# A change to a kernel

A Trainium2 kernel in raw Bass. Each change is traced through the code before it is run; then its result is given, and at the end why.

## The inputs

From the reference program:

~~~python
D_MODEL = 1024
BATCH = 1
SEQ = 128
DEPTH = 2
DEC_BATCH = 1
DEC_SEQ = 128
PAST_LEN = 128
GRID_W = 64
N_MIXERS = 2
EPS = 1e-6
D_RNN = 1280
LRU_BLOCKS = 16
LRU_BLOCK = D_RNN // LRU_BLOCKS
CONV_W = 4
CONV_LEFT = 2
LRU_C = 8.0
N_HEADS = 8
HEAD_DIM = 64
V_DIM = 2 * HEAD_DIM
QK_W = N_HEADS * 2 * HEAD_DIM
ROPE_PAIRS = HEAD_DIM // 4
ROPE_THETA = 10000.0
Q_BLOCK = 128
N_EXPERTS = 64
N_GROUPS = 8
TOPK_GROUPS = 4
TOP_K = 8
D_EXPERT = 256
D_SHARED = 256
ROUTED_SCALE = 2.5
kernel_name = 'hybrid_rglru_diffattn_moe_diffusion_step'
_drawn_inputs = setup_inputs
def setup_inputs(seed: int = 0) -> dict:
    key = jax.random.key(seed)
    ks = jax.random.split(key, 32)
    n_lru = (DEPTH + N_MIXERS - 1) // N_MIXERS
    n_attn = DEPTH // N_MIXERS
    D = D_MODEL
    def nrm(k, shape, scale):
        return jax.random.normal(k, shape, jnp.float32) * scale
    u = jax.random.uniform(ks[15], (n_lru, 2, D_RNN), jnp.float32, 0.9, 0.999)
    return {
        'x_prompt': nrm(ks[0], (BATCH, SEQ, D), 1.0),
        'x_sample': nrm(ks[1], (DEC_BATCH, DEC_SEQ, D), 1.0),
        'c': nrm(ks[2], (DEC_BATCH, D), 1.0),
        'state_lru': nrm(ks[3], (DEC_BATCH, n_lru, 2, D_RNN), 0.5),
        'cache_k': nrm(ks[4], (DEC_BATCH, n_attn, PAST_LEN, N_HEADS, 2 * HEAD_DIM), 1.0),
        'cache_v': nrm(ks[5], (DEC_BATCH, n_attn, PAST_LEN, N_HEADS, V_DIM), 1.0),
        'c_ctx': nrm(ks[6], (D,), 1.0),
        'mod_w': nrm(ks[7], (DEPTH, D, 6 * D), 0.5 * D ** -0.5),
        'mod_b': nrm(ks[8], (DEPTH, 6 * D), 0.02),
        'norm_g': 1.0 + nrm(ks[9], (DEPTH, 4, D), 0.05),
        'lru_w_in': nrm(ks[10], (n_lru, D, 2 * D_RNN), D ** -0.5),
        'lru_conv_w': nrm(ks[11], (n_lru, CONV_W, D_RNN), CONV_W ** -0.5),
        'lru_conv_b': nrm(ks[12], (n_lru, D_RNN), 0.02),
        'lru_gate_w': nrm(ks[13], (n_lru, 2, 2, LRU_BLOCKS, LRU_BLOCK, LRU_BLOCK), LRU_BLOCK ** -0.5),
        'lru_gate_b': nrm(ks[14], (n_lru, 2, 2, D_RNN), 0.1),
        'lru_lambda': jnp.log(u) - jnp.log1p(-u),
        'lru_w_out': nrm(ks[16], (n_lru, D_RNN, D), D_RNN ** -0.5),
        'attn_w_qkv': nrm(ks[17], (n_attn, D, 3 * QK_W), D ** -0.5),
        'attn_lambda': nrm(ks[18], (n_attn, 4, HEAD_DIM), 0.1),
        'attn_subln': 1.0 + nrm(ks[19], (n_attn, V_DIM), 0.05),
        'attn_w_o': nrm(ks[20], (n_attn, N_HEADS * V_DIM, D), (N_HEADS * V_DIM) ** -0.5),
        'moe_router': nrm(ks[21], (DEPTH, D, N_EXPERTS), D ** -0.5),
        'moe_router_bias': nrm(ks[22], (DEPTH, N_EXPERTS), 0.01),
        'moe_w_gate': nrm(ks[23], (DEPTH, N_EXPERTS, D, D_EXPERT), D ** -0.5),
        'moe_w_up': nrm(ks[24], (DEPTH, N_EXPERTS, D, D_EXPERT), D ** -0.5),
        'moe_w_down': nrm(ks[25], (DEPTH, N_EXPERTS, D_EXPERT, D), D_EXPERT ** -0.5),
        'shared_w_gate': nrm(ks[26], (DEPTH, D, D_SHARED), D ** -0.5),
        'shared_w_up': nrm(ks[27], (DEPTH, D, D_SHARED), D ** -0.5),
        'shared_w_down': nrm(ks[28], (DEPTH, D_SHARED, D), D_SHARED ** -0.5),
    }
def setup_inputs(seed=0):
    import zlib
    import numpy as np
    out = dict(_drawn_inputs(seed))
    spreads = {}
    factors = {}
    for name, (base, spread) in spreads.items():
        noise = np.random.default_rng([zlib.crc32(name.encode()), seed]).standard_normal(out[name].shape)
        drawn = base * np.exp(spread * noise) if base else spread * noise
        out[name] = __import__('jax').numpy.asarray(drawn.astype(out[name].dtype))
    for name, factor in factors.items():
        out[name] = (out[name] * factor).astype(out[name].dtype)
    return out
~~~

## The kernel

This version passes the check below. Parts that the changes do not touch are left out, as marked.

~~~python
import math
from collections import namedtuple
from contextlib import ExitStack
import numpy as np
import concourse.bass as bass
from concourse import mybir
F32 = mybir.dt.float32
I32 = mybir.dt.int32
U32 = mybir.dt.uint32
ALU = mybir.AluOpType
ACT = mybir.ActivationFunctionType
AX = mybir.AxisListType.X
P = 128
NS = 2
T = NS * P
D = 1024
KD = D // P
R = 1280
KR = R // P
BLK = 80
HALF = 640
H = 8
HD = 64
E = 64
# ... lines 25 to 34 left out
LAM0 = 0.8 - 0.6 * math.exp(-0.3)
# ... lines 36 to 42 stand in the diff
N_QKV, N_WO = 92, 98
G_START = [0, 0, 128, 256, 384]
G_END = [256, 384, 512, 640, 640]
G_OFF = [0, 256, 640, 1024, 1408]
# ... lines 47 to 53 stand in the diff
    c[:, C_TRI:C_TRI + P] = np.triu(np.ones((P, P)))
    c[:, C_ONE:C_ONE + P] = 1.0
# ... lines 56 to 61 stand in the diff
    ar = (t // 64).astype(np.float32)[:, None] * freqs
    ac = (t % 64).astype(np.float32)[:, None] * freqs
    c[:, C_COS:C_COS + HD] = np.concatenate([np.cos(ar), np.cos(ar), np.cos(ac), np.cos(ac)], 1)
# ... lines 65 to 83 stand in the diff
PAIR_SEMAPHORES = """
# ... lines 85 to 90 left out
        self.eng, self.sem, self.n = eng, sem, 0
    def keep(self, ins):
        ins.then_inc(self.sem, 1)
        self.n += 1
    def settle(self):
        self.eng.wait_ge(self.sem, self.n)
# ... lines 97 to 99 left out
def trunk(nc, a, outs):
    y_prompt, y_sample, new_state, new_k, new_v = outs
    ctx = ExitStack()
    with ctx:
        def sb(name, shape, dt=F32):
            return ctx.enter_context(nc.sbuf_tensor(name, shape, dt))
# ... lines 106 to 108 left out
            *[sem[f"x{L}_{n}"] for n in ["loaded"] + PAIR_SEMAPHORES]) for L in (0, 1)]
        ring = sb("ring", [P, RING, SLOT])
        con = sb("con", [P, C_N])
        x = sb("x", [P, NS, D])
        hT = sb("hT", [P, KD, T])
        ggb = sb("ggb", [P, NS, D])
        diag = sb("diag", [P, 16, P])
# ... lines 116 to 122 stand in the diff
        stat = sb("stat", [P, 4, NS])
        bias = sb("bias", [P, 2, E])
        lamrow = sb("lamrow", [P, 4, HD])
        lam = sb("lam", [P, 8])
        W = sb("W", [P, 15440])
        PS = ctx.enter_context(nc.psum_tensor("PS", [P, 8, 512], F32))
        ident, tri, ones = con[:, C_ID:C_ID + P], con[:, C_TRI:C_TRI + P], con[:, C_ONE:C_ONE + P]
        iota, ecol, epsc = con[:, C_IOTA:C_IOTA + 64], con[:, C_E:C_E + 1], con[:, C_EPS:C_EPS + 1]
# ... lines 131 to 145 left out
        gel, xc = c(KR, T), c(KR, T)
# ... lines 147 to 152 stand in the diff
        hl = sb("hl", [P, 2, KR])
# ... lines 154 to 156 left out
        S = [c(NS, P), c(NS, P)]
# ... lines 158 to 160 left out
        scores, sel, masked, rep, mask, comb, pp = (c(NS, E) for _ in range(7))
# ... lines 162 to 172 left out
        qkv = c(3, NS, D)
        kv_c = c(2, D)
# ... lines 175 to 182 stand in the diff
        ROW_SOURCES = [
# ... lines 184 to 201 left out
        neglam = vecs[:, 2, 90:110]
# ... lines 203 to 208 stand in the diff
                cols, hs = slice(half * 512, (half + 1) * 512), slice(half * 4, half * 4 + 4)
# ... lines 210 to 212 left out
        def slot(n):
# ... lines 214 to 219 stand in the diff
            v = ap.unsqueeze(axis)
# ... lines 221 to 223 left out
        def ring_view(n, k, width):
            return slot(n)[:, 0:k * width].rearrange("p (k n) -> p k n", k=k)
        block = ctx.enter_context(nc.Block())
        @block.sync
        def _(eng):
            def load_rows(n, src, k, width):
                v = ring_view(n, k, width)
                done = sem[f"slot{n % RING}_loaded"]
                if k == 2:
                    pieces = [(slice(0, 1), slice(0, width)), (slice(1, 2), slice(0, width // 2)),
                              (slice(1, 2), slice(width // 2, width))]
                else:
                    cut = {8: (0, 3, 6, 8), 5: (0, 2, 4, 5)}[k]
                    pieces = [(slice(p, q), slice(0, width)) for p, q in zip(cut, cut[1:])]
                for rows_, cols in pieces:
                    eng.dma_start(v[:, rows_, cols], src[:, rows_, cols]).then_inc(done, 16)
# ... lines 240 to 268 left out
            def extra_loads(L):
# ... lines 270 to 273 left out
                with eng.Fori(0, XITEMS // 2) as i:
                    with eng.If(i * 2 < count):
                        eng.wait_ge(xs.s_ready, i + 1)
                        for q in range(2):
# ... lines 278 to 292 stand in the diff
                          [:, 5 * j:5 * j + 5, :], 5, D)
# ... lines 294 to 318 left out
        @block.gpsimd
# ... lines 320 to 326 stand in the diff
                store = store.rearrange("p (h n) -> p h n", h=2)
                src = a["lru_gate_w"][0, d, g].rearrange("(h b) i j -> b i h j", h=2)
                for b in range(8):
                    r = b * BLK
                    while r < (b + 1) * BLK:
                        k = r // P
                        end = min((k + 1) * P, (b + 1) * BLK)
# ... lines 334 to 348 left out
        def _(eng):
            def mm(out, lhsT, rhs, first, last):
                return eng.matmul(out, lhsT, rhs, start=first, stop=last, skip_group_check=True)
            def norm_in(n):
                for b in range(4):
                    st, half = divmod(b, 2)
                    eng.wait_ge(s.xn_ready, 2 * n + st + 1)
                    for i in range(4):
                        k = half * 4 + i
                        ins = eng.transpose(PS[:, 4 + b, i * P:(i + 1) * P],
                                            junk2[:, st, k * P:(k + 1) * P], ident)
                    ins.then_inc(s.xT_turned, 1)
                eng.wait_ge(s.hT_dve, 2 * (n + 1))
                eng.wait_ge(s.hT_act, 2 * (n + 1))
# ... lines 363 to 369 left out
            eng.wait_ge(s.consts_loaded, 16)
            eng.wait_ge(s.rows_loaded, 16 * ROW_LOADS)
# ... lines 372 to 391 stand in the diff
                elif c >= 14:
                    eng.wait_ge(s.xr_ready, c - 13)
                w = ring_view(n, KD, HALF)
                for k in range(KD):
# ... lines 396 to 401 stand in the diff
                eng.wait_ge(sem[f"gate{j}_loaded"], 16 * GATE_DMAS)
                store = ring[:, j, 0:2 * G_HALF].rearrange("p (h n) -> p h n", h=2)
                for c in range(KR):
# ... lines 405 to 407 left out
                    half, cc = divmod(c, 5)
                    for k in G_INPUTS[cc]:
                        at = G_OFF[k] + cc * P - G_START[k]
# ... lines 411 to 480 left out
            def moe(L):
# ... lines 482 to 511 left out
                eng.wait_ge(s.sh_h, 2 * (L + 1))
# ... lines 513 to 521 stand in the diff
                        for fc in range(2):
# ... lines 523 to 525 left out
                eng.wait_ge(s.nb_ready, L + 1)
# ... lines 527 to 582 left out
            for j in range(6):
                loaded(eng, N_QKV + j)
                w = ring_view(N_QKV + j, KD, 512)
                for st in range(NS):
                    if j >= 2:
                        eng.wait_ge((s.qkv_act, s.qkv_dve)[st], j - 1)
# ... lines 589 to 591 left out
                    ins.then_inc(s.qkv_summed, 1)
            sum_ggb(2)
# ... lines 594 to 639 stand in the diff
                eng.wait_ge(s.o_normed, 1)
# ... lines 641 to 658 left out
        def _(eng):
            act = Steps(eng, s.act_step)
            eng.dma_start(con[:, :], a["constants"]).then_inc(s.consts_loaded, 16)
            for tile_, at, n, src in ROW_SOURCES:
# ... lines 663 to 671 stand in the diff
                    eng.wait_ge(s.consts_loaded, 16)
                else:
                    eng.wait_ge(s.x_new, 2 * n)
                for st in range(NS):
                    act.settle()
                    act.keep(eng.activation(junk[:, :], x[:, st, :], ACT.Square, accum_out=stat[:, 0, st:st + 1]))
                act.settle()
                eng.activation(stat[:, 1, :], stat[:, 0, :], ACT.Sqrt, scale=1.0 / D, bias=epsc).then_inc(s.rms_in, 1)
                if n == 0:
                    eng.wait_ge(s.mods_ready, 1)
                for b in (1, 3):
                    st, half = divmod(b, 2)
                    eng.wait_ge(s.xT_turned, 4 * n + b + 1)
                    for i in range(4):
                        k = half * 4 + i
                        ins = eng.activation(hT[:, k, st * P:(st + 1) * P], PS[:, 4 + b, i * P:(i + 1) * P],
                                             ACT.Identity, scale=amod[:, n, k, st:st + 1],
                                             bias=bmod(n)[:, k, st:st + 1])
                    ins.then_inc(s.hT_act, 1)
            def copy_ggb(n):
                for b in range(4):
                    eng.wait_ge(s.ggb_summed, 4 * n + b + 1)
                    eng.copy(ggb[:, b // 2, b % 2 * 512:(b % 2 + 1) * 512], PS[:, 4 + b, :]).then_inc(s.ggb_ready, 1)
            def norm_out(n):
                eng.wait_ge(s.mixer_done if n % 2 == 0 else s.y_done, n // 2 + 1)
                for st in range(NS):
                    act.settle()
                    act.keep(eng.activation(junk[:, :], Y[:, st, :], ACT.Square, accum_out=stat[:, 2, st:st + 1]))
# ... lines 700 to 715 stand in the diff
                    eng.wait_ge(s.dir_done, 1)
                for g in range(2):
                    for c in range(KR):
                        i = (2 * d + g) * KR + c
                        eng.wait_ge(s.gate_summed, i + 1)
                        eng.activation((RA, IU)[g][:, c, :], PS[:, 4 + i % 4, 0:T], ACT.Sigmoid,
                                       bias=gate_bias(2 * d + g, c)).then_inc(s.gates_ready, 1)
# ... lines 723 to 791 left out
            eng.dma_start(kv_c[:, 1], a["cache_v"][0, 0].rearrange("t h e -> t (h e)")).then_inc(s.cache_loaded, 16)
            norm_in(2)
            for j in range(6):
                eng.wait_ge(s.qkv_summed, 2 * j + 1)
                eng.copy(qkv[:, j // 2, 0, j % 2 * 512:(j % 2 + 1) * 512], PS[:, 2 * j % 4, :]).then_inc(s.qkv_act, 1)
            copy_ggb(2)
# ... lines 798 to 829 stand in the diff
            for b in (1, 3):
                st, half = divmod(b, 2)
                eng.wait_ge(s.oT_turned, b + 1)
                eng.activation(oT[:, 4 * half:4 * half + 4, st * P:(st + 1) * P],
                               PS[:, 4 + b, :].rearrange("p (h t) -> p h t", h=4), ACT.Copy,
                               scale=lam[:, 6:7]).then_inc(s.oT_act, 1)
# ... lines 836 to 838 left out
        def _(eng):
            dve = Steps(eng, s.dve_step)
            def norm_in(n):
                eng.wait_ge(s.rms_in, n + 1)
                dve.keep(eng.reciprocal(stat[:, 1, :], stat[:, 1, :]))
                dve.settle()
                for st in range(NS):
                    eng.tensor_scalar(junk2[:, st, :], x[:, st, :], stat[:, 1, st:st + 1], None, ALU.mult)\
                       .then_inc(s.xn_ready, 1)
                for b in (0, 2):
                    st, half = divmod(b, 2)
                    eng.wait_ge(s.xT_turned, 4 * n + b + 1)
                    for i in range(4):
                        k = half * 4 + i
                        ins = eng.tensor_scalar(hT[:, k, st * P:(st + 1) * P], PS[:, 4 + b, i * P:(i + 1) * P],
                                                amod[:, n, k, st:st + 1], bmod(n)[:, k, st:st + 1],
                                                ALU.mult, ALU.add)
                    ins.then_inc(s.hT_dve, 1)
                eng.wait_ge(s.xT_turned, 4 * n + 4)
                for b in range(4):
                    for i in range(4):
                        ins = eng.tensor_scalar(diag[:, 4 * b + i, :], ident,
                                                gg[:, n, (b % 2) * 4 + i, b // 2:b // 2 + 1], None, ALU.mult)
                    ins.then_inc(s.diag_ready, 1)
            def residual(n):
# ... lines 864 to 871 left out
                for st in range(NS):
                    eng.tensor_tensor(x[:, st, :], x[:, st, :], junk2[:, st, :], ALU.add).then_inc(s.x_new, 1)
            eng.wait_ge(s.vecs_turned, 1)
# ... lines 875 to 891 stand in the diff
            dve.settle()
# ... lines 893 to 906 left out
            dve.settle()
# ... lines 908 to 919 stand in the diff
                dve.settle()
                for q in range(2):
                    dve.keep(eng.scalar_tensor_tensor(out=amod[:, 2 * L + q], in0=modT[:, L, 24 * q + 8:24 * q + 16],
                                                      scalar=1.0, in1=bc(gvec(L, 2 * q), 2, NS),
                                                      op0=ALU.add, op1=ALU.mult))
# ... lines 925 to 935 stand in the diff
# ... lines 936 to 939 left out
                for t in range(1, 4):
                    dve.settle()
                    ins = eng.scalar_tensor_tensor(out=y, in0=xpad[:, c, :, t:t + P], scalar=conv_w(t, c),
                                                   in1=y, op0=ALU.mult, op1=ALU.add)
# ... lines 944 to 949 stand in the diff
                    dve.keep(eng.tensor_tensor(sq[:, c % 2, :], RA[:, c, :], RA[:, c, :], ALU.mult))
                    dve.settle()
                    eng.scalar_tensor_tensor(out=Q[:, c, :], in0=sq[:, c % 2, :], scalar=1.0, in1=Q[:, c, :],
                                             op0=ALU.add, op1=ALU.mult).then_inc(s.q_ready, 1)
                eng.wait_ge(s.ix_ready, d + 1)
# ... lines 955 to 994 left out
            def copy_weights(sg_, j):
                eng.wait_ge(sg_.wT_turned, j + 1)
# ... lines 997 to 1003 stand in the diff
# ... lines 1004 to 1046 left out
            def moe(L):
# ... lines 1048 to 1060 left out
                eng.wait_ge(s.ranks_done, L + 1)
# ... lines 1062 to 1064 left out
                dve.settle()
# ... lines 1066 to 1072 stand in the diff
                dve.settle()
                dve.keep(eng.tensor_tensor(nb[0:E, 0, 3:4], nb[0:E, 0, 0:1], nb[0:E, 0, 1:2], ALU.add))
                dve.settle()
                eng.tensor_tensor(nb[0:E, 0, 4:5], nb[0:E, 0, 3:4], nb[0:E, 0, 2:3], ALU.add).then_inc(s.nb_ready, 1)
                eng.wait_ge(s.hi_done, L + 1)
                eng.wait_ge(s.nb_ready, L + 1)
# ... lines 1079 to 1121 left out
                with eng.Fori(0, XITEMS // 2) as i:
                    with eng.If(i * 2 < count):
# ... lines 1124 to 1127 left out
                        copy_down(xs, i)
# ... lines 1129 to 1198 stand in the diff
            for b in (0, 2):
                st, half = divmod(b, 2)
                eng.wait_ge(s.oT_turned, b + 1)
                eng.tensor_scalar(oT[:, 4 * half:4 * half + 4, st * P:(st + 1) * P],
                                  PS[:, 4 + b, :].rearrange("p (h t) -> p h t", h=4), lam[:, 6:7], None,
                                  ALU.mult).then_inc(s.oT_dve, 1)
# ... lines 1205 to 1222 left out
~~~

## The check

Each version is built for the chip and then run in the instruction-level simulator with its race detector on. The run must end, and the outputs must be finite and agree with the reference within bounds. A version can fail by a data race, a semaphore race, a deadlock, NaN or inf, wrong values, a read of memory that it has not written, or a refusal by the build. The simulator fills memory that was never written with NaN and refuses most reads of bytes that still belong to an earlier tile.

## Change 1, to the kernel above

~~~diff
--- before.py
+++ after.py
@@ -36,7 +36,10 @@
 SCALE = HD ** -0.5
 RING = 4
 SLOT = 6144
-N_MOD, N_WIN, N_GATE, N_WOUT = 0, 16, 20, 24
+MB = 768
+N_WIN = (8, 11, 14, 17)
+N_MOD = (0, 1, 2, 3, 4, 5, 6, 7, 9, 10, 12, 13, 15, 16, 18, 19)
+N_GATE, N_WOUT = 20, 24
 N_ROUTER = (26, 102)
 N_SHARED = (27, 103)
 N_EXPERT = (28, 104)
@@ -47,7 +50,8 @@
 G_HALF = 1664
 G_INPUTS = [[k for k in range(5) if G_START[k] <= c * P < G_END[k]] for c in range(5)]
 C_ID, C_TRI, C_ONE, C_IOTA, C_E, C_EPS, C_COS, C_SIN = 0, 128, 256, 384, 448, 449, 450, 514
-C_N = 578
+C_SEL = 578
+C_N = 580
 def constants():
     c = np.zeros((P, C_N), np.float32)
     c[:, C_ID:C_ID + P] = np.eye(P)
@@ -56,6 +60,8 @@
     c[:, C_IOTA:C_IOTA + 64] = np.arange(64)
     c[:, C_E] = np.arange(P)
     c[:, C_EPS] = EPS
+    for stream in range(NS):
+        c[stream::32, C_SEL + stream] = 1.0
     pairs = HD // 4
     freqs = (10000.0 ** (-np.arange(pairs, dtype=np.float32) / pairs)).astype(np.float32)
     t = np.arange(P)
@@ -65,19 +71,19 @@
     c[:, C_SIN:C_SIN + HD] = np.concatenate([-np.sin(ar), np.sin(ar), -np.sin(ac), np.sin(ac)], 1)
     return c
 SEMAPHORES = """
-consts_loaded rows_loaded x_loaded bias_loaded lambda_loaded cache_loaded
+consts_loaded rows_loaded x_loaded vectors_loaded cache_loaded
 dve_first slot0_loaded slot1_loaded slot2_loaded slot3_loaded
 down0_loaded down1_loaded down2_loaded down3_loaded
 gate0_loaded gate1_loaded gate2_loaded gate3_loaded gate_zeroed
-vecs_turned vecs_ready cond_ready mod_done mods_ready dve_step act_step
+vecs_turned vecs_ready cond_ready mod_summed mod_act mod_dve mod_done mods_ready dve_step act_step
 rms_in xn_ready xT_turned hT_dve hT_act diag_ready ggb_summed ggb_ready
 win_done gelu_ready xr_ready xc_ready gate_summed gates_ready tanh_exp_done q_ready m_ready
-ix_ready u_ready dir_done decay_exp decay_ready yT_ready wout_half mixer_done
+ix_ready u_ready dir_done exps_done decay_ready yT_ready wout_half mixer_done
 state_ready state_turned state_copied state_stored rms_out x_new
 logits_done scores_ready xm_turned xm_dve xm_act sh_summed sh_silu sh_h sh_done
-mask_ready ranks_done counts_done pos_ready nb_ready hi_done m_cols_ready ppT_turned ppT_ready
+mask_ready ranks_done pos_ready nb_ready hi_done m_cols_ready ppT_turned ppT_ready
 xtable_done xtable_ready
-lam_sums lam_exp lam_ready qkv_summed qkv_act qkv_dve roped qk_turned qkT_act qkT_dve
+lam_ready qkv_summed qkv_act qkv_dve roped qk_turned qkT_act qkT_dve
 sc_done nm_ready p_ready w_ready wt_turned wt_ready pv_done o_copied o_squared o_rms o_normed oT_turned
 oT_act oT_dve wo_done kv_stored outputs_stored y_done
 """.split()
@@ -116,7 +122,7 @@
         junk = sb("junk", [P, D])
         rows = sb("rows", [P, 4, P])
         vecs = sb("vecs", [P, 4, P])
-        condT = sb("condT", [P, NS, KD])
+        condT = sb("condT", [P, KD, 32])
         modT = sb("modT", [P, 2, 48, NS])
         amod = sb("amod", [P, 4, KD, NS])
         gg = sb("gg", [P, 4, KD, NS])
@@ -147,6 +153,7 @@
         xpad_flat = c(KR * NS * 132)
         xpad = xpad_flat.rearrange("p (c s t) -> p c s t", c=KR, s=NS)
         Q = xpad_flat[:, 0:KR * T].rearrange("p (c t) -> p c t", c=KR)
+        mrow = W[:, c.at:c.at + 4 * MB].rearrange("p (b h n) -> p b h n", b=4, h=2)
         RA, IU, HF = c(KR, T), c(KR, T), c(KR, T)
         sq = sb("sq", [P, 2, T])
         sp = sb("sp", [P, 6, 2 * KR])
@@ -175,8 +182,8 @@
         qT, kT = c(H, NS, P), c(H, 3, P)
         ot = qkv[:, 0]
         oT = hT
-        rope = hT[:, :, :].rearrange("p (w k) n -> p w (k n)", w=2)
-        pr, wmix, wmT = c(2, 2, T), c(2, T), c(2, T)
+        rope = W[:, c.at:c.at + 2 * D].rearrange("p (w n) -> p w n", w=2)
+        pr = c(2, 4, T)
         sst = sb("sst", [P, 5, 16, 2])
         def as_rows(v):
             return v.rearrange("(k p) -> k p", p=P)
@@ -203,6 +210,8 @@
         def bmod(n):
             return modT[:, n // 2, 24 * (n % 2):24 * (n % 2) + 8]
         junk2 = diag[:, :, :].rearrange("p (s k) n -> p s (k n)", s=NS)
+        wmix = diag[:, 0:8, :].rearrange("p (u k) n -> p u (k n)", u=2)
+        wmT = diag[:, 8:16, :].rearrange("p (u k) n -> p u (k n)", u=2)
         TURNS = []
         for st, dst in ((0, 2), (None, 0), (1, 1)):
             for half in range(2):
@@ -214,6 +223,11 @@
             return ring[:, n % RING]
         def loaded(eng, n):
             eng.wait_ge(sem[f"slot{n % RING}_loaded"], slot_value(n))
+        def used(n):
+            return (s.win_done, 5 * (N_WIN.index(n) + 1)) if n in N_WIN else (s.mod_summed, N_MOD.index(n) + 1)
+        def mod_banks(m):
+            b = 2 * (m % 2) if m < 8 else 4
+            return slice(b, b + 2)
         def gvec(i, j):
             return vecs[:, 0, (i * 4 + j) * KD:(i * 4 + j + 1) * KD]
         def bc(ap, axis, n):
@@ -278,15 +292,17 @@
                             e = eng.value_load(xtab[0:1, bass.ds(i * 2 + q, 1)], min_val=0, max_val=E - 1)
                             load_gate_up(q, a["moe_w_gate"][L, e], a["moe_w_up"][L, e], xs.loaded)
                             load_down(q, a["moe_w_down"][L, e], xs.loaded)
-            for n in range(16):
+            for n in range(N_GATE):
                 if n >= RING:
-                    eng.wait_ge(s.mod_done, n - RING + 1)
-                load_rows(n, a["mod_w"][n // 8].rearrange("(k p) n -> p k n", p=P)
-                          [:, :, (n % 8) * 768:(n % 8 + 1) * 768], KD, 768)
-            for j in range(4):
-                eng.wait_ge(s.mod_done, 12 + j + 1)
-                load_rows(N_WIN + j, a["lru_w_in"][0].rearrange("(k p) n -> p k n", p=P)
-                          [:, :, j * HALF:(j + 1) * HALF], KD, HALF)
+                    eng.wait_ge(*used(n - RING))
+                if n in N_WIN:
+                    j = N_WIN.index(n)
+                    load_rows(n, a["lru_w_in"][0].rearrange("(k p) n -> p k n", p=P)
+                              [:, :, j * HALF:(j + 1) * HALF], KD, HALF)
+                else:
+                    L, j = divmod(N_MOD.index(n), 8)
+                    load_rows(n, a["mod_w"][L].rearrange("(k p) n -> p k n", p=P)
+                              [:, :, j * MB:(j + 1) * MB], KD, MB)
             for j in range(2):
                 eng.wait_ge(s.gate_summed, KR * (j + 1))
                 load_rows(N_WOUT + j, a["lru_w_out"][0].rearrange("(k p) n -> p k n", p=P)
@@ -320,7 +336,7 @@
         def _(eng):
             for j in range(4):
                 d, g = divmod(j, 2)
-                eng.wait_ge(s.win_done, 5 * (j + 1))
+                eng.wait_ge(*used(N_GATE + j - RING))
                 store = ring[:, j, 0:2 * G_HALF]
                 eng.memset(store, 0.0).then_inc(s.gate_zeroed, 1)
                 eng.wait_ge(s.gate_zeroed, j + 1)
@@ -372,20 +388,38 @@
             for i, (n, at) in enumerate(ROW_TILES):
                 ins = eng.transpose(PS[:, 7, at:at + n], rows[0:n, i, :], ident[0:n, 0:n])
             ins.then_inc(s.vecs_turned, 1)
+            def sum_mod(m):
+                loaded(eng, N_MOD[m])
+                if m == 9 or 2 <= m < 8 or m in (10, 11, 12):
+                    eng.wait_ge(s.mod_dve, m - 1 if m < 8 else m)
+                if 2 <= m < 8 or m > 12:
+                    eng.wait_ge(s.mod_act, m - 1 if m < 8 else m - 4)
+                w = ring_view(N_MOD[m], KD, MB)
+                for half in range(2):
+                    for k in range(KD):
+                        g = 32 * (k % 4)
+                        ins = mm(PS[g:g + 32, mod_banks(m).start + half, 0:MB // 2], condT[:, k, :],
+                                 w[:, k, half * MB // 2:(half + 1) * MB // 2], k < 4, k >= 4)
+                ins.then_inc(s.mod_summed, 1)
+            def turn_mod(m):
+                if m < 12:
+                    eng.wait_ge(s.mod_dve, m + 1)
+                if m < 8 or m >= 12:
+                    eng.wait_ge(s.mod_act, m + 1 if m < 8 else m - 3)
+                for i in range(6):
+                    at = 2 * (m % 8 * 6 + i)
+                    ins = mm(PS[:, 5 + m // 8, at:at + 2], mrow[:, m % 4, i // 3, i % 3 * P:(i % 3 + 1) * P],
+                             con[:, C_SEL:C_SEL + 2], True, True)
+                ins.then_inc(s.mod_done, 1)
             eng.wait_ge(s.cond_ready, 1)
-            for n in range(16):
-                L, blk = divmod(n, 8)
-                loaded(eng, n)
-                w = ring_view(n, KD, 768)
-                for j in range(6):
-                    m = blk * 6 + j
-                    for k in range(KD):
-                        ins = mm(PS[:, 5 + L, 2 * m:2 * m + 2], w[:, k, j * P:(j + 1) * P], condT[:, :, k],
-                                 k == 0, k == KD - 1)
-                ins.then_inc(s.mod_done, 1)
+            for m in range(9):
+                if m < 8:
+                    sum_mod(m)
+                if m:
+                    turn_mod(m - 1)
             norm_in(0)
             for c in range(2 * KR):
-                n = N_WIN + c // 5
+                n = N_WIN[c // 5]
                 loaded(eng, n)
                 if 4 <= c < 14:
                     eng.wait_ge(s.gelu_ready, c - 3)
@@ -396,6 +430,13 @@
                     ins = mm(PS[:, c % 4, 0:T], w[:, k, c % 5 * P:(c % 5 + 1) * P], hT[:, k, :],
                              k == 0, k == KD - 1)
                 ins.then_inc(s.win_done, 1)
+                if c % 5 == 4:
+                    for m in (8 + 2 * (c // 5), 9 + 2 * (c // 5)):
+                        sum_mod(m)
+                        if m > 8:
+                            turn_mod(m - 1)
+            turn_mod(15)
+            eng.wait_ge(s.mods_ready, 2)
             sum_ggb(0)
             eng.wait_ge(s.xc_ready, KR)
             for j in range(4):
@@ -513,9 +554,9 @@
                 eng.wait_ge(s.mask_ready, L + 1)
                 mm(PS[:, 4, 0:E], tri, mask[:, 0, :], True, True)
                 mm(PS[:, 4, E:2 * E], ones, mask[:, 0, :], True, False)
-                mm(PS[:, 4, E:2 * E], tri, mask[:, 1, :], False, True).then_inc(s.ranks_done, 1)
+                mm(PS[:, 4, E:2 * E], tri, mask[:, 1, :], False, True)
                 mm(PS[0:E, 5, 0:1], mask[:, 0, :], ones[:, 0:1], True, False)
-                mm(PS[0:E, 5, 0:1], mask[:, 1, :], ones[:, 0:1], False, True).then_inc(s.counts_done, 1)
+                mm(PS[0:E, 5, 0:1], mask[:, 1, :], ones[:, 0:1], False, True).then_inc(s.ranks_done, 1)
                 w = slot(N_SHARED[L])[:, 4096:6144].rearrange("p (c n) -> p c n", c=2)
                 for st in range(NS):
                     for half in range(2):
@@ -594,46 +635,56 @@
             eng.wait_ge(s.qkv_act, 6)
             eng.wait_ge(s.qkv_dve, 6)
             eng.wait_ge(s.cache_loaded, 32)
-            for g, (src, _) in enumerate(TURNS):
-                if g >= 4:
-                    eng.wait_ge((s.qkT_act, s.qkT_dve)[g % 2], g // 2 - 1)
-                if g == 6:
-                    eng.wait_ge(s.roped, 1)
-                for i in range(4):
-                    ins = eng.transpose(PS[:, 4 + g % 4, i * P:(i + 1) * P], src[:, i * P:(i + 1) * P], ident)
-                ins.then_inc(s.qk_turned, 1)
+            def turn_qk(first, end):
+                for g in range(first, end):
+                    if g >= 4:
+                        eng.wait_ge((s.qkT_act, s.qkT_dve)[g % 2], g // 2 - 1)
+                    if g >= 6:
+                        eng.wait_ge(s.roped, 2)
+                    for i in range(4):
+                        ins = eng.transpose(PS[:, 4 + g % 4, i * P:(i + 1) * P],
+                                            TURNS[g][0][:, i * P:(i + 1) * P], ident)
+                    ins.then_inc(s.qk_turned, 1)
+            turn_qk(0, 10)
             eng.wait_ge(s.qkT_act, 5)
             eng.wait_ge(s.qkT_dve, 5)
-            for step in range(NS * H + 2):
-                if step < NS * H:
-                    j = step
-                    st, h = divmod(j, H)
-                    if j >= 2:
-                        eng.wait_ge(s.p_ready, 2 * (j - 1))
-                    for comp in range(2):
-                        lo = comp * HD
-                        keys = kT[lo:lo + HD, h, 2, :] if st == 0 else \
-                            kT[lo:lo + HD, h, 0:2, :].rearrange("p a t -> p (a t)")
-                        ins = mm(PS[:, 2 * (j % 2) + comp, 0:P * (st + 1)], qT[lo:lo + HD, h, st, :], keys,
-                                 True, True)
+            for step in range(H + 2):
+                if step < H:
+                    u = step
+                    st = u // 4
+                    if u >= 2:
+                        eng.wait_ge(s.p_ready, u - 1)
+                    for hh in range(2):
+                        h = 2 * (u % 4) + hh
+                        for comp in range(2):
+                            lo = comp * HD
+                            keys = kT[lo:lo + HD, h, 2, :] if st == 0 else \
+                                kT[lo:lo + HD, h, 0:2, :].rearrange("p a t -> p (a t)")
+                            ins = mm(PS[:, 2 * (u % 2) + hh, comp * T:comp * T + P * (st + 1)],
+                                     qT[lo:lo + HD, h, st, :], keys, True, True)
                     ins.then_inc(s.sc_done, 1)
-                if 1 <= step <= NS * H:
-                    j = step - 1
-                    eng.wait_ge(s.w_ready, j + 1)
-                    for kt in range(j // H + 1):
-                        ins = eng.transpose(PS[:, 4 + j % 2, kt * P:(kt + 1) * P],
-                                            wmix[:, j % 2, kt * P:(kt + 1) * P], ident)
+                if 1 <= step <= H:
+                    u = step - 1
+                    eng.wait_ge(s.w_ready, u + 1)
+                    if u >= 2:
+                        eng.wait_ge(s.wt_ready, u - 1)
+                    for i in range(2 * (u // 4 + 1)):
+                        ins = eng.transpose(PS[:, 4 + u % 2, i * P:(i + 1) * P],
+                                            wmix[:, u % 2, i * P:(i + 1) * P], ident)
                     ins.then_inc(s.wt_turned, 1)
                 if step >= 2:
-                    j = step - 2
-                    st, h = divmod(j, H)
-                    eng.wait_ge(s.wt_ready, j + 1)
-                    if j >= 2:
-                        eng.wait_ge(s.o_copied, j - 1)
+                    u = step - 2
+                    st = u // 4
+                    eng.wait_ge(s.wt_ready, u + 1)
+                    if u >= 2:
+                        eng.wait_ge(s.o_copied, u - 1)
                     vals = [qkv[:, 2, 0]] if st == 0 else [kv_c[:, 1], qkv[:, 2, 1]]
-                    for kt, v in enumerate(vals):
-                        ins = mm(PS[:, 6 + j % 2, 0:P], wmT[:, j % 2, kt * P:(kt + 1) * P],
-                                 v[:, h * P:(h + 1) * P], kt == 0, kt == len(vals) - 1)
+                    for hh in range(2):
+                        h = 2 * (u % 4) + hh
+                        for kt, v in enumerate(vals):
+                            at = (hh * len(vals) + kt) * P
+                            ins = mm(PS[:, 6 + u % 2, hh * P:(hh + 1) * P], wmT[:, u % 2, at:at + P],
+                                     v[:, h * P:(h + 1) * P], kt == 0, kt == len(vals) - 1)
                     ins.then_inc(s.pv_done, 1)
             for b in range(4):
                 st, half = divmod(b, 2)
@@ -663,9 +714,9 @@
                 eng.dma_start(rows[at:at + n, tile_, :], src).then_inc(s.rows_loaded, 16)
             eng.dma_start(x[:, 0, :], a["x_prompt"][0]).then_inc(s.x_loaded, 16)
             eng.dma_start(x[:, 1, :], a["x_sample"][0]).then_inc(s.x_loaded, 16)
-            eng.dma_start(bias[:, :, :], a["moe_router_bias"].partition_broadcast(P)).then_inc(s.bias_loaded, 16)
+            eng.dma_start(bias[:, :, :], a["moe_router_bias"].partition_broadcast(P)).then_inc(s.vectors_loaded, 16)
             eng.dma_start(lamrow[:, :, :], a["attn_lambda"][0].partition_broadcast(P))\
-               .then_inc(s.lambda_loaded, 16)
+               .then_inc(s.vectors_loaded, 16)
             def norm_in(n):
                 if n == 0:
                     eng.wait_ge(s.x_loaded, 32)
@@ -700,16 +751,27 @@
                 act.settle()
                 eng.activation(stat[:, 3, :], stat[:, 2, :], ACT.Sqrt, scale=1.0 / D, bias=epsc)\
                    .then_inc(s.rms_out, 1)
-            eng.wait_ge(s.vecs_ready, 1)
-            eng.activation(condT[:, :, :].rearrange("p s k -> p (s k)"), vecs[:, 0, 64:80], ACT.Silu)\
+            def copy_mod(m, halves):
+                eng.wait_ge(s.mod_summed, m + 1)
+                if m >= 4:
+                    eng.wait_ge(s.mod_done, m - 3)
+                b = mod_banks(m).start
+                eng.copy(mrow[:, m % 4, 0:halves], PS[:, b:b + halves, 0:MB // 2]).then_inc(s.mod_act, 1)
+            eng.wait_ge(s.vecs_ready, 2)
+            eng.activation(condT[:, :, 0:NS].rearrange("p k s -> p s k"),
+                           vecs[:, 0, 64:80].rearrange("p (s k) -> p s k", s=NS), ACT.Silu)\
                .then_inc(s.cond_ready, 1)
             eng.wait_ge(s.dve_first, 2)
-            eng.activation(sp[:, 1, :], sp[:, 0, :], ACT.Exp).then_inc(s.decay_exp, 1)
-            eng.activation(lam[:, 2:4], lam[:, 0:2], ACT.Exp).then_inc(s.lam_exp, 1)
+            eng.activation(sp[:, 1, :], sp[:, 0, :], ACT.Exp).then_inc(s.exps_done, 1)
+            eng.activation(lam[:, 2:4], lam[:, 0:2], ACT.Exp).then_inc(s.exps_done, 1)
+            for m in range(8):
+                copy_mod(m, 1)
             norm_in(0)
             for c in range(KR):
                 eng.wait_ge(s.win_done, c + 1)
                 eng.activation(gel[:, c, :], PS[:, c % 4, 0:T], ACT.Gelu_apprx_tanh).then_inc(s.gelu_ready, 1)
+            for m in range(12, 16):
+                copy_mod(m, 2)
             copy_ggb(0)
             for d in range(2):
                 if d:
@@ -798,32 +860,38 @@
             for g in range(0, 10, 2):
                 eng.wait_ge(s.qk_turned, g + 1)
                 eng.copy(TURNS[g][1], PS[:, 4 + g % 4, :].rearrange("p (h t) -> p h t", h=4)).then_inc(s.qkT_act, 1)
-            for step in range(NS * H + 2):
-                if step < NS * H:
-                    j = step
-                    eng.wait_ge(s.nm_ready, j + 1)
-                    if j >= 2:
-                        eng.wait_ge(s.w_ready, j - 1)
-                    for comp in range(2):
-                        n = P * (j // H + 1)
-                        eng.activation(pr[:, j % 2, comp, 0:n], PS[:, 2 * (j % 2) + comp, 0:n], ACT.Exp,
-                                       scale=SCALE, bias=sst[:, 0, j, comp:comp + 1],
-                                       accum_out=sst[:, 1, j, comp:comp + 1]).then_inc(s.p_ready, 1)
-                if 1 <= step <= NS * H:
-                    j = step - 1
-                    eng.wait_ge(s.wt_turned, j + 1)
-                    if j >= 2:
-                        eng.wait_ge(s.pv_done, j - 1)
-                    n = P * (j // H + 1)
-                    eng.copy(wmT[:, j % 2, 0:n], PS[:, 4 + j % 2, 0:n]).then_inc(s.wt_ready, 1)
+            for step in range(H + 2):
+                if step < H:
+                    u = step
+                    eng.wait_ge(s.nm_ready, u + 1)
+                    if u >= 2:
+                        eng.wait_ge(s.w_ready, u - 1)
+                    n = P * (u // 4 + 1)
+                    for i in range(4):
+                        hh, comp = divmod(i, 2)
+                        ins = eng.activation(pr[:, u % 2, i, 0:n],
+                                             PS[:, 2 * (u % 2) + hh, comp * T:comp * T + n], ACT.Exp,
+                                             scale=SCALE, bias=sst[:, 0, 2 * u + hh, comp:comp + 1],
+                                             accum_out=sst[:, 1, 2 * u + hh, comp:comp + 1])
+                        if i < 3:
+                            act.keep(ins)
+                    ins.then_inc(s.p_ready, 1)
+                if 1 <= step <= H:
+                    u = step - 1
+                    eng.wait_ge(s.wt_turned, u + 1)
+                    if u >= 2:
+                        eng.wait_ge(s.pv_done, u - 1)
+                    n = 2 * P * (u // 4 + 1)
+                    eng.copy(wmT[:, u % 2, 0:n], PS[:, 4 + u % 2, 0:n]).then_inc(s.wt_ready, 1)
                 if step >= 2:
-                    j = step - 2
-                    st, h = divmod(j, H)
-                    eng.wait_ge(s.o_copied, j + 1)
-                    if j:
-                        eng.wait_ge(s.o_squared, j)
-                    eng.activation(junk[:, 0:P], ot[:, st, h * P:(h + 1) * P], ACT.Square,
-                                   accum_out=sst[:, 3, j, 0:1]).then_inc(s.o_squared, 1)
+                    u = step - 2
+                    eng.wait_ge(s.o_copied, u + 1)
+                    for hh in range(2):
+                        h = 2 * (u % 4) + hh
+                        if u:
+                            eng.wait_ge(s.o_squared, 2 * u + hh - 1)
+                        eng.activation(junk[:, hh * P:(hh + 1) * P], ot[:, u // 4, h * P:(h + 1) * P], ACT.Square,
+                                       accum_out=sst[:, 3, 2 * u + hh, 0:1]).then_inc(s.o_squared, 1)
             eng.wait_ge(s.o_squared, 16)
             eng.activation(sst[:, 3, :, 1], sst[:, 3, :, 0], ACT.Sqrt, scale=1.0 / P, bias=epsc)\
                .then_inc(s.o_rms, 1)
@@ -875,17 +943,18 @@
             for i, (n, at) in enumerate(ROW_TILES):
                 ins = eng.tensor_copy(vecs[:, i, 0:n], PS[:, 7, at:at + n])
             ins.then_inc(s.vecs_ready, 1)
+            eng.memset(condT[:, :, :], 0.0).then_inc(s.vecs_ready, 1)
             eng.wait_ge(s.vecs_ready, 1)
             dve.keep(eng.tensor_scalar(sp[:, 4, :], neglam, -1.0, None, ALU.mult))
             dve.settle()
             eng.tensor_tensor(sp[:, 0, :], sp[:, 4, :], neglam, ALU.min).then_inc(s.dve_first, 1)
-            eng.wait_ge(s.lambda_loaded, 16)
+            eng.wait_ge(s.vectors_loaded, 32)
             dve.keep(eng.tensor_tensor(junk2[:, 0, 0:128].rearrange("p (a d) -> p a d", a=2),
                                        lamrow[:, 0:4:2, :], lamrow[:, 1:4:2, :], ALU.mult))
             dve.settle()
             eng.tensor_reduce(lam[:, 0:2], junk2[:, 0, 0:128].rearrange("p (a d) -> p a d", a=2), AX, ALU.add)\
                .then_inc(s.dve_first, 1)
-            eng.wait_ge(s.decay_exp, 1)
+            eng.wait_ge(s.exps_done, 1)
             dve.keep(eng.tensor_scalar(sp[:, 2, :], sp[:, 1, :], 2.0, None, ALU.add))
             dve.settle()
             dve.keep(eng.reciprocal(sp[:, 2, :], sp[:, 2, :]))
@@ -908,12 +977,19 @@
             dve.keep(eng.tensor_tensor(sp[:, 3, :], sp[:, 3, :], sp[:, 4, :], ALU.add))
             dve.settle()
             eng.tensor_scalar(sp[:, 5, :], sp[:, 3, :], -8.0, None, ALU.mult).then_inc(s.decay_ready, 1)
-            eng.wait_ge(s.lam_exp, 1)
+            eng.wait_ge(s.exps_done, 2)
             dve.keep(eng.tensor_tensor(lam[:, 5:6], lam[:, 3:4], lam[:, 2:3], ALU.subtract))
             dve.settle()
             eng.tensor_scalar(lam[:, 4:5], lam[:, 5:6], -LAM0, None, ALU.add).then_inc(s.lam_ready, 1)
             eng.tensor_scalar(lam[:, 6:7], vecs[:, 3, 20:21], 1.0 - LAM0, None, ALU.mult).then_inc(s.lam_ready, 1)
-            for L in range(2):
+            def copy_mod(m, halves):
+                eng.wait_ge(s.mod_summed, m + 1)
+                if m >= 4:
+                    eng.wait_ge(s.mod_done, m - 3)
+                b = mod_banks(m)
+                eng.tensor_copy(mrow[:, m % 4, 2 - halves:2], PS[:, b.stop - halves:b.stop, 0:MB // 2])\
+                   .then_inc(s.mod_dve, 1)
+            def adaln_vectors(L):
                 eng.wait_ge(s.mod_done, 8 * (L + 1))
                 dve.keep(eng.tensor_tensor(modT[:, L], PS[:, 5 + L, 0:96].rearrange("p (m s) -> p m s", s=NS),
                                            bc(vecs[:, 1, 48 * L:48 * L + 48], 2, NS), ALU.add))
@@ -925,11 +1001,16 @@
                     dve.keep(eng.tensor_tensor(gg[:, 2 * L + q], modT[:, L, 24 * q + 16:24 * q + 24],
                                                bc(gvec(L, 2 * q + 1), 2, NS), ALU.mult))
                 dve.settle()
-            eng.tensor_copy(lam[:, 7:8], epsc).then_inc(s.mods_ready, 1)
+                eng.tensor_copy(lam[:, 7:8], epsc).then_inc(s.mods_ready, 1)
+            for m in range(8):
+                copy_mod(m, 1)
+            adaln_vectors(0)
             norm_in(0)
             dve.keep(eng.memset(xpad[:, :, :, 0:2], 0.0))
             dve.keep(eng.memset(xpad[:, :, :, 130:132], 0.0))
             dve.settle()
+            for m in range(8, 12):
+                copy_mod(m, 2)
             for c in range(KR):
                 eng.wait_ge(s.win_done, KR + c + 1)
                 eng.tensor_copy(xpad[:, c, :, 2:130], PS[:, (KR + c) % 4, 0:T].rearrange("p (s t) -> p s t", s=NS))\
@@ -944,6 +1025,7 @@
                     if t < 3:
                         dve.keep(ins)
                 ins.then_inc(s.xc_ready, 1)
+            adaln_vectors(1)
             for d in range(2):
                 for c in range(KR):
                     eng.wait_ge(s.tanh_exp_done, 2 * (d * KR + c + 1))
@@ -997,7 +1079,7 @@
                 eng.tensor_copy(wT, PS[:, 7, 256:512]).then_inc(sg_.wT_ready, 1)
             def route(L):
                 eng.wait_ge(s.scores_ready, L + 1)
-                eng.wait_ge(s.bias_loaded, 16)
+                eng.wait_ge(s.vectors_loaded, 32)
                 dve.keep(eng.tensor_tensor(sel, scores, bc(bias[:, L, :], 1, NS), ALU.add))
                 dve.settle()
                 for st in range(NS):
@@ -1066,7 +1148,7 @@
                 dve.keep(eng.tensor_copy(comI[:, 0:E, :].rearrange("p e s -> p s e"), comb))
                 eng.tensor_scalar(posI[:, 0:E, :].rearrange("p e s -> p s e"), pp, -1.0, None, ALU.add)\
                    .then_inc(s.pos_ready, 1)
-                eng.wait_ge(s.counts_done, L + 1)
+                eng.wait_ge(s.ranks_done, L + 1)
                 for i in range(3):
                     dve.keep(eng.tensor_scalar(nb[0:E, 0, i:i + 1], PS[0:E, 5, 0:1], float(SLOTS * (i + 1)), None,
                                                ALU.is_gt))
@@ -1129,70 +1211,76 @@
                         copy_weights(xs, i)
                 residual(n)
             moe(0)
-            norm_in(2)
-            for j in range(6):
-                eng.wait_ge(s.qkv_summed, 2 * j + 2)
-                eng.tensor_copy(qkv[:, j // 2, 1, j % 2 * 512:(j % 2 + 1) * 512], PS[:, (2 * j + 1) % 4, :])\
-                   .then_inc(s.qkv_dve, 1)
-            for g in (1, 3, 5):
-                eng.wait_ge(s.qk_turned, g + 1)
-                eng.tensor_copy(TURNS[g][1], PS[:, 4 + g % 4, :].rearrange("p (h t) -> p h t", h=4))\
-                   .then_inc(s.qkT_dve, 1)
-            eng.wait_ge(s.qkv_dve, 6)
-            for w in range(2):
+            def rope_in_place(w):
                 src = qkv[:, w, 1].rearrange("p (h a b j) -> p h a b j", h=2 * H, a=2, b=2)
                 rot = rope[:, w].rearrange("p (h a b j) -> p h a b j", h=2 * H, a=2, b=2)
                 sn = con[:, C_SIN:C_SIN + HD].rearrange("p (a b j) -> p a b j", a=2, b=2)
                 for b in range(2):
                     dve.keep(eng.tensor_tensor(rot[:, :, :, b, :], src[:, :, :, 1 - b, :],
                                                bc(sn[:, :, b, :], 1, 2 * H), ALU.mult))
-            dve.settle()
-            for w in range(2):
+                dve.settle()
                 src = qkv[:, w, 1].rearrange("p (h d) -> p h d", h=2 * H)
                 dve.keep(eng.tensor_tensor(src, src, bc(con[:, C_COS:C_COS + HD], 1, 2 * H), ALU.mult))
-            dve.settle()
-            for w in range(2):
-                ins = eng.tensor_tensor(qkv[:, w, 1], qkv[:, w, 1], rope[:, w], ALU.add)
-                if w == 0:
-                    dve.keep(ins)
-            ins.then_inc(s.roped, 1)
+                dve.settle()
+                eng.tensor_tensor(qkv[:, w, 1], qkv[:, w, 1], rope[:, w], ALU.add).then_inc(s.roped, 1)
+            norm_in(2)
+            for j in range(6):
+                eng.wait_ge(s.qkv_summed, 2 * j + 2)
+                eng.tensor_copy(qkv[:, j // 2, 1, j % 2 * 512:(j % 2 + 1) * 512], PS[:, (2 * j + 1) % 4, :])\
+                   .then_inc(s.qkv_dve, 1)
+                if j in (1, 3):
+                    eng.wait_ge(s.qkv_dve, j + 1)
+                    rope_in_place(j // 2)
+            for g in (1, 3, 5):
+                eng.wait_ge(s.qk_turned, g + 1)
+                eng.tensor_copy(TURNS[g][1], PS[:, 4 + g % 4, :].rearrange("p (h t) -> p h t", h=4))\
+                   .then_inc(s.qkT_dve, 1)
             for g in (7, 9):
                 eng.wait_ge(s.qk_turned, g + 1)
                 eng.tensor_copy(TURNS[g][1], PS[:, 4 + g % 4, :].rearrange("p (h t) -> p h t", h=4))\
                    .then_inc(s.qkT_dve, 1)
             eng.wait_ge(s.lam_ready, 2)
-            for step in range(NS * H + 2):
-                if step < NS * H:
-                    j = step
-                    eng.wait_ge(s.sc_done, j + 1)
-                    n = P * (j // H + 1)
-                    b0 = 2 * (j % 2)
-                    dve.keep(eng.tensor_reduce(sst[:, 0, j, :], PS[:, b0:b0 + 2, 0:n], AX, ALU.max))
+            for step in range(H + 2):
+                if step < H:
+                    u = step
+                    eng.wait_ge(s.sc_done, u + 1)
+                    n = P * (u // 4 + 1)
+                    b0 = 2 * (u % 2)
+                    top = sst[:, 0, 2 * u:2 * u + 2, :]
+                    dve.keep(eng.tensor_reduce(
+                        top, PS[:, b0:b0 + 2, :].rearrange("p h (c n) -> p h c n", c=2)[:, :, :, 0:n], AX, ALU.max))
                     dve.settle()
-                    eng.tensor_scalar(sst[:, 0, j, :], sst[:, 0, j, :], -SCALE, None, ALU.mult)\
-                       .then_inc(s.nm_ready, 1)
-                if 1 <= step <= NS * H:
-                    j = step - 1
-                    n = P * (j // H + 1)
-                    eng.wait_ge(s.p_ready, 2 * (j + 1))
-                    dve.keep(eng.reciprocal(sst[:, 2, j, :], sst[:, 1, j, :]))
+                    eng.tensor_scalar(top, top, -SCALE, None, ALU.mult).then_inc(s.nm_ready, 1)
+                if 1 <= step <= H:
+                    u = step - 1
+                    n = P * (u // 4 + 1)
+                    eng.wait_ge(s.p_ready, u + 1)
+                    dve.keep(eng.reciprocal(sst[:, 2, 2 * u:2 * u + 2, :], sst[:, 1, 2 * u:2 * u + 2, :]))
                     dve.settle()
-                    dve.keep(eng.tensor_scalar(pr[:, j % 2, 1, 0:n], pr[:, j % 2, 1, 0:n], sst[:, 2, j, 1:2],
-                                               lam[:, 4:5], ALU.mult, ALU.mult))
+                    for hh in range(2):
+                        p1 = pr[:, u % 2, 2 * hh + 1, 0:n]
+                        dve.keep(eng.tensor_scalar(p1, p1, sst[:, 2, 2 * u + hh, 1:2], lam[:, 4:5],
+                                                   ALU.mult, ALU.mult))
                     dve.settle()
-                    if j >= 2:
-                        eng.wait_ge(s.wt_turned, j - 1)
-                    eng.scalar_tensor_tensor(out=wmix[:, j % 2, 0:n], in0=pr[:, j % 2, 0, 0:n],
-                                             scalar=sst[:, 2, j, 0:1], in1=pr[:, j % 2, 1, 0:n],
-                                             op0=ALU.mult, op1=ALU.add).then_inc(s.w_ready, 1)
+                    if u >= 2:
+                        eng.wait_ge(s.wt_turned, u - 1)
+                    for hh in range(2):
+                        ins = eng.scalar_tensor_tensor(out=wmix[:, u % 2, hh * n:(hh + 1) * n],
+                                                       in0=pr[:, u % 2, 2 * hh, 0:n],
+                                                       scalar=sst[:, 2, 2 * u + hh, 0:1],
+                                                       in1=pr[:, u % 2, 2 * hh + 1, 0:n],
+                                                       op0=ALU.mult, op1=ALU.add)
+                        if hh == 0:
+                            dve.keep(ins)
+                    ins.then_inc(s.w_ready, 1)
                 if step >= 2:
-                    j = step - 2
-                    st, h = divmod(j, H)
-                    eng.wait_ge(s.pv_done, j + 1)
-                    eng.tensor_copy(ot[:, st, h * P:(h + 1) * P], PS[:, 6 + j % 2, 0:P]).then_inc(s.o_copied, 1)
+                    u = step - 2
+                    eng.wait_ge(s.pv_done, u + 1)
+                    eng.tensor_copy(ot[:, u // 4, u % 4 * T:(u % 4 + 1) * T], PS[:, 6 + u % 2, 0:T])\
+                       .then_inc(s.o_copied, 1)
             eng.wait_ge(s.o_rms, 1)
             dve.keep(eng.reciprocal(sst[:, 3, :, 1], sst[:, 3, :, 1]))
-            eng.wait_ge(s.o_copied, 16)
+            eng.wait_ge(s.o_copied, H)
             dve.settle()
             v = ot.rearrange("p s (h e) -> p (s h) e", h=H)
             eng.tensor_tensor(v, v, bc(sst[:, 3, :, 1], 2, P), ALU.mult).then_inc(s.o_normed, 1)
~~~

### Trace

1. Hunks in order.
 - Constants: `MB`, interleaved `N_WIN` and `N_MOD`, and `C_SEL` columns, so `C_N` is 580.
 - Semaphores: `vectors_loaded`, `exps_done` and `mod_summed/act/dve` enter; `counts_done` and four others go.
 - Buffers: `condT` [P, KD, 32]; `mrow` over the start of `RA`/`IU`; `rope` over `pr`; `wmix`/`wmT` in `diag`.
 - Sync and gpsimd: ring waits use `used(n)`.
 - PE: `sum_mod`/`turn_mod` on banks 0-6; attention by head pairs.
 - ACT and DVE: `copy_mod`, `adaln_vectors`, early rope, paired softmax.

2. Ring order. Sync loads 0..19 and waits `used(n - RING)`. n=4 waits `mod_summed` 1. n=12 waits for tile 8, which is `win_done` 5. n=19 waits for tile 15, at index 12, so `mod_summed` 13. PE consumes 0..7, 8, 9, 10, 11, 12, 13, 14 and so on to 19, which is the load order, so no load waits on a later one. The gates take tiles 16, 17, 18 and 19: `mod_summed` 14, `win_done` 20, `mod_summed` 15 and 16. Each covers the last reader of slots 0..3. A modulation tile is 8*768 = 6144, exactly `SLOT`.

3. `condT`. DVE memsets all of it with `vecs_ready` 2. ACT waits 2, then writes `condT[:, :, 0:NS]`. Columns 2..31 are therefore zero, not NaN, when PE passes `cond_ready`.

4. `sum_mod` arithmetic. k=0..3 start quadrants 0, 32, 64 and 96; k=4..7 add into the same four. The Trainium skill's PSUM page clears written bits per bank and quadrant, so the four starts do not disturb one another. Every partition of `PS[:, b, 0:384]` is written. `turn_mod` sums rows `stream::32` through `C_SEL`, giving the sum over all eight k. Output column `2 * (m % 8 * 6 + i)` reaches 94, so 96 columns match the read in `adaln_vectors`. Column tile starts of 0/32/64/96 are legal.

5. First-phase counts. `sum_mod(2)` waits 1 on both copy semaphores, freeing banks 0-1. `sum_mod(7)` waits 6. `copy_mod(4)` waits `mod_done` 1, so `mrow` slot 0 has been read. `turn_mod(7)` waits both at 8, so banks 0-3 are free before the win loop. DVE reads bank 5 in `adaln_vectors(0)` before it issues `xn_ready`; PE's norm transposes into banks 4-7 wait for that.

6. Second phase, banks 4-5. Could `sum_mod(8)`, which has no wait on the copy semaphores, hit bank 5 in use? PE's `norm_in` ends with `hT_dve` and `hT_act`, behind both the evacuation and adaln. That closes it. `sum_mod(9)` waits `mod_dve` 9, the copy of m=8. `sum_mod(12)` waits 12; `sum_mod(13)` waits `mod_act` 9, the copy of m=12, since ACT has 8 before it. `turn_mod(15)` waits 12. Turns of m>=8 go to bank 6, free since norm.

7. Deadlock in that phase. DVE copies 8..11 before its xr copies. m=11 is summed after c=9, while PE first needs `xr_ready` at c=14. ACT copies 12..15 after the ten gelus, needing `win_done` 10, and PE needs `gelu_ready` 10 only at c=13. `adaln_vectors(1)` needs `mod_done` 16, which no later DVE work precedes; PE then waits `mods_ready` 2. No cycle.

8. `mrow` against `RA`/`IU`. It spans 3072 elements from `c.at`, over `RA` and 512 of `IU`. The first later writers shown are ACT's sigmoids, behind `gate_summed`, which PE issues after `mods_ready` 2 and `turn_mod(15)`. Ordered.

9. Merged semaphores. `vectors_loaded` has two DMAs and both waiters ask for the full 32. `exps_done` 1 and 2 come in order from ACT. `ranks_done` now sits on the last of the five routing matmuls; PE completes matmuls in program order, so banks 4 and 5 are both covered.

10. Rope. After j=1 and j=3 DVE waits `qkv_dve` 2 and 4, both halves of q, then of k. `roped` reaches 2, and PE asks for it at g>=6. `TURNS` lists stream 0, the cache, then stream 1; its inner lines are left out, but the old wait also began at g=6. The rope span of 2048 equals `pr`'s 2*4*256; ACT writes `pr` only after `nm_ready`, behind rope on DVE.

11. Attention indices. u=0: st 0, heads 0 and 1, sst rows 0 and 1. u=5: st 1, heads 2 and 3, rows 10 and 11. u=7: rows 14 and 15. `2u+hh` equals 8*st+h. `wmix` holds hh*n+kt*P, read at `(hh * len(vals) + kt) * P`, the same layout; 512 columns fit. Guards at u=2: `p_ready` 1, `w_ready` 1, `wt_turned` 1, `wt_ready` 1, `pv_done` 1, `o_copied` 1, each the release of u=0. `o_squared` at u=1 waits 1 and 2, the previous use of each `junk` half; the total is 16.

12. `diag` reuse. `sum_ggb(2)` reads `diag` on PE before the scores, and DVE writes `wmix` only after `sc_done` and `p_ready`. ACT writes `wmT` after `wt_turned`. The final readers are PE's, and `pv_done` returns to DVE before residual reuse.

13. Score banks. Old code put comp 0 and comp 1 in `PS[:, 2 * (j % 2) + comp, ...]`, two banks. New code puts both in bank `2 * (u % 2) + hh`, at columns 0 and 256. The operands start at partitions 0 and 64 with K=64, so they are two row tiles. The skill's PSUM page says different row tiles must not write one bank together, and that the chip raises a collision. No semaphore stands between these matmuls, so this is a real hazard on silicon. Whether the simulator's detector pairs two instructions of the same in-order TensorE queue is not settled by anything printed. Numerically, each is a lone start matmul on disjoint columns, so a later clear of the written bits loses nothing.

14. Reduction and space. `top` is [P,2,2], matching the reduced `p h c n` view. `condT` grows by 960 bytes and `con` by 8; some allocations are left out, so no total can be formed.

15. Weighing. Counts, ring order, aliases and shapes all close. The riskiest new access is the shared score bank of step 13: values there are safe, but a detector that models row-tile bank conflicts would report B. The riskiest alias, `mrow` over `RA`, closes by ACT's wait on `gate_summed`, which PE's gate matmuls raise after `turn_mod(15)`. The forecast is a pass, with B as the main alternative.

Verdict before the run: it passes the check (chance of passing: 70 in 100).

### Result

The version failed with a data race.

~~~text
PsumBankConflict: PSUM bank conflict (core 0): PE WRITE(PS) and the earlier PE WRITE(PS) both use PSUM bank 0, partitions 0-31, and nothing orders them: the earlier instruction is PE instruction #2521 and engine PE is only synchronized with PE instructions through #2520. PSUM collision: two Tensor Engine matmuls from different row tiles (stationary operands at SBUF partitions 0 and 64, tiling mode 64x128) write the same PSUM bank quadrant (partitions 0-127 and 0-127) without ordering. The PE array runs different row tiles of one tiling mode concurrently; on trn2 this is NRT error 1004 (PSUM_COLLISION) at 4 or more fp32 columns per matmul and silently wrong sums at 1-2 columns.
Prior Instruction I-2293 :  PE Matmult wait:S[qkT_dve]>=5 out=[dt.float32@PS_set:[[4096, 128], [1, 128]]] in=[dt.float32@W_set+10496:[[15440, 64], [1, 128]], dt.float32@W_set+8192:[[15440, 64], [1, 128]]] start_tensor_calc=True stop_tensor_calc=True tile_size=(64, 128) tile_position=(0, 0) 
Current Instruction I-2294 :  PE Matmult out=[dt.float32@PS_set+256:[[4096, 128], [1, 128]]] in=[dt.float32@W_set+998656:[[15440, 64], [1, 128]], dt.float32@W_set+996352:[[15440, 64], [1, 128]]] start_tensor_calc=True stop_tensor_calc=True tile_size=(64, 128) tile_position=(64, 0) 
~~~

## Trying a fix

Step 13 found this. Its two score matmuls are I-2293 and I-2294: row tiles (0, 0) and (64, 0), bank 0, columns 0 and 256. Each bank must hold one `comp`, for both heads. The exponentials and the maximum must read that same layout.

~~~diff
--- before.py
+++ after.py
@@ -661,5 +661,5 @@
                             keys = kT[lo:lo + HD, h, 2, :] if st == 0 else \
                                 kT[lo:lo + HD, h, 0:2, :].rearrange("p a t -> p (a t)")
-                            ins = mm(PS[:, 2 * (u % 2) + hh, comp * T:comp * T + P * (st + 1)],
+                            ins = mm(PS[:, 2 * (u % 2) + comp, hh * T:hh * T + P * (st + 1)],
                                      qT[lo:lo + HD, h, st, :], keys, True, True)
                     ins.then_inc(s.sc_done, 1)
@@ -871,5 +871,5 @@
                         hh, comp = divmod(i, 2)
                         ins = eng.activation(pr[:, u % 2, i, 0:n],
-                                             PS[:, 2 * (u % 2) + hh, comp * T:comp * T + n], ACT.Exp,
+                                             PS[:, 2 * (u % 2) + comp, hh * T:hh * T + n], ACT.Exp,
                                              scale=SCALE, bias=sst[:, 0, 2 * u + hh, comp:comp + 1],
                                              accum_out=sst[:, 1, 2 * u + hh, comp:comp + 1])
@@ -1249,5 +1249,5 @@
                     top = sst[:, 0, 2 * u:2 * u + 2, :]
                     dve.keep(eng.tensor_reduce(
-                        top, PS[:, b0:b0 + 2, :].rearrange("p h (c n) -> p h c n", c=2)[:, :, :, 0:n], AX, ALU.max))
+                        top, PS[:, b0:b0 + 2, :].rearrange("p c (h n) -> p h c n", h=2)[:, :, :, 0:n], AX, ALU.max))
                     dve.settle()
                     eng.tensor_scalar(top, top, -SCALE, None, ALU.mult).then_inc(s.nm_ready, 1)
~~~

Bank `2 * (u % 2) + comp` now only ever receives row tile `64 * comp`, also at u+2, so the two row tiles never share a bank. The view `p h c n` still matches `top`, with bank and column strides exchanged. No count or space changes. The permuted view is a small risk; a later fault in the paired softmax, which the first run may not have reached, is the larger one. Chance of passing: 88 in 100.

The patched version passed the check.

The run confirms the repair: with one `comp` to a bank the check passes; no chip ran the patched version. It cures the fault, adds no wait and keeps the head pairs. The forecast's "now only ever receives row tile" holds only inside the score loop: banks 0-3 also take full-height matmuls, such as `PS[:, c % 4, 0:T]` in the input projection.

## Why change 1 failed

The rule is on the Trainium skill's PSUM page: different row tiles of one tiling mode may not write one bank and quadrant unordered, and disjoint columns do not help. Before the change, `2 * (j % 2) + comp` gave the two tiles separate banks. The fault is real on the chip too: the page measured error 1004 at 4 or more fp32 columns, and each score matmul writes at least 128.

The trace in hindsight. Step 13 reached the pair and the rule, called it "a real hazard on silicon", and then let it go. It held that whether the detector pairs two instructions of one TensorE queue "is not settled by anything printed". That gave too little weight to the PSUM rule it had just cited: two unordered TensorE writes from different row tiles of one tiling mode into one bank and quadrant collide, and the check runs with a race detector on. Program order on the queue was thus treated as a possible ordering, though the skill's PSUM page leaves the synchronisation to software.

Step 15's "values there are safe" is false: disjoint columns show only that the two outputs do not overlap, while both writes still use one bank and collide there.

Step 1 miscounts the removed semaphores: besides `counts_done` five go (`bias_loaded`, `lambda_loaded`, `decay_exp`, `lam_sums` and `lam_exp`), not four, which has no bearing on the fault. The patched version differs from the failing one only in the score layout that step 13 describes.

To carry over. When a change repacks outputs of matmuls with fewer than 128 contraction rows, list each matmul's operand start partition beside its PSUM bank. Two different row tiles of one tiling mode in one bank and quadrant with nothing that orders their writes are a fault even on one queue and at disjoint columns.
